# A change to a kernel

A Trainium2 kernel in raw Bass. Each change is traced through the code before it is run; then its result is given, and at the end why.

## The inputs

From the reference program:

~~~python
D_MODEL = 1024
BATCH = 1
SEQ = 256
DEPTH = 2
CHUNK = 64
MEM_LEN = 256
N_MIXERS = 2
N_A = (DEPTH + 1) // 2
N_B = DEPTH // 2
D_LRU = D_MODEL // 2
LRU_BLOCKS = 8
LRU_BLK = D_LRU // LRU_BLOCKS
CONV_WIDTH = 4
LRU_C = 8.0
FOX_HEADS = 8
FOX_HD = 64
FOX_WIDTH = FOX_HEADS * FOX_HD
Q_BLOCK = 128
XA_HEADS = 4
XA_HD = 128
XA_WIDTH = XA_HEADS * XA_HD
D_FF = 4 * D_MODEL
EPS = 1e-6
NEG_INF = -1e30
HG_HEADS = 4
HG_DIM = 128
HG_WIDTH = HG_HEADS * HG_DIM
HG_CHUNK = 64
NSA_HEADS = 8
NSA_KV_HEADS = 2
NSA_GROUP = NSA_HEADS // NSA_KV_HEADS
NSA_DIM = 64
NSA_WIDTH = NSA_HEADS * NSA_DIM
NSA_KV_WIDTH = NSA_KV_HEADS * NSA_DIM
CMP_LEN = 32
CMP_STRIDE = 16
CMP_HIDDEN = 256
SLC_LEN = 64
SLC_TOP = 16
SLC_QBLOCK = 32
WINDOW = 512
SWA_QBLOCK = 128
N_BRANCH = 3
MIX_WIDTH = HG_WIDTH + NSA_WIDTH
D_FF_2 = ((8 * D_MODEL + 3 * 256 - 1) // (3 * 256)) * 256
ROPE_THETA = 10000.0
RMS_EPS = 1e-6
NEG = -1e30
FORCED_SCORE = 1e9
IN_WIDTH = sum(IN_SPLITS)
_drawn_inputs = setup_inputs
def setup_inputs(seed=0):
    out = dict(first_inputs(seed))
    for name, value in second_inputs(seed + 1).items():
        if name != "x":
            out[name + "_2"] = value
    return out
def setup_inputs(seed=0):
    import zlib
    import numpy as np
    out = dict(_drawn_inputs(seed))
    spreads = {}
    factors = {'norm_mem': 7.459,
     'xa_q_gain': 8.0,
     'xa_k_gain': 8.0,
     'b_rgate': 31.944,
     'b_igate': 26.403,
     'fox_q_gain': 8.0,
     'fox_k_gain': 8.0,
     'hg_lb_logits_2': 28.389,
     'hg_gnorm_2': 12.535,
     'q_gain_2': 8.0,
     'k_gain_2': 8.0,
     'cmp_pe_k_2': 8.0,
     'cmp_pe_v_2': 12.547,
     'b_forget': 30.8,
     'norm_ffn_2': 6.295}
    for name, (base, spread) in spreads.items():
        noise = np.random.default_rng([zlib.crc32(name.encode()), seed]).standard_normal(out[name].shape)
        drawn = base * np.exp(spread * noise) if base else spread * noise
        out[name] = __import__('jax').numpy.asarray(drawn.astype(out[name].dtype))
    for name, factor in factors.items():
        out[name] = (out[name] * factor).astype(out[name].dtype)
    return out
~~~

## The kernel

This version passes the check below. Parts that the changes do not touch are left out, as marked.

~~~python
from contextlib import ExitStack
import concourse.bass as bass
import numpy as np
from concourse import mybir
ACT = mybir.ActivationFunctionType
ALU = mybir.AluOpType
AX = mybir.AxisListType
F32 = mybir.dt.float32
F32R = mybir.dt.float32r
U32 = mybir.dt.uint32
P = 128
T = 256
# ... lines 13 to 17 left out
BLK = 512
UNIT = 1024
NRAW = 8
NSPLIT = 4
AHEAD = NSPLIT - 1
# ... lines 23 to 28 left out
NCMP = (T - 32) // 16 + 1
LEVELS = 8
# ... lines 31 to 52 left out
def bc(ap, axis, n):
    v = ap.unsqueeze(axis)
    shape = list(v.shape)
    shape[axis] = n
    return v.broadcast_to(shape)
class Fill:
    def __init__(self, bank, turn):
        self.bank, self.turn, self.pos, self.need = bank, turn, None, None
def program(nc, a):
    ctx = ExitStack()
    with ctx:
# ... lines 64 to 70 left out
        XT = (XT2[:, :, 0, :], XT2[:, :, 1, :])
        with nc.sbuf_tensor("mixf", [P, 2 * KT * T], F32) as mixf:
# ... lines 73 to 88 left out
        def slot(i, w):
            return scr[:, i * SLOT:i * SLOT + w]
# ... lines 91 to 101 left out
        def sm(name, w):
            if name not in small_at:
                at = sum(v for _, v in small_at.values())
                assert at + w <= NSMALL, name
                small_at[name] = (at, w)
            at, w0 = small_at[name]
            assert w0 == w, name
            return small[:, at:at + w]
# ... lines 110 to 114 left out
        bank_full = [sem(f"bank_full{i}") for i in range(8)]
# ... lines 116 to 118 left out
        def ev(name):
            if name not in events:
                events[name] = sem("ev_" + name)
            return events[name]
        counts = {}
        def chain(eng, name, ins):
            counts[name] = counts.get(name, 0) + 1
            ins.then_inc(ev(name), 1)
            eng.wait_ge(ev(name), counts[name])
# ... lines 128 to 141 left out
        fills = {}
# ... lines 143 to 167 left out
        cvals, cpT, chrep = mixf[:, 2048:2560], mixf[:, 2560:2816], mixf[:, 2048:2048 + 16 * NCMP]
# ... lines 169 to 175 left out
        def _(pe):
# ... lines 177 to 181 left out
            def close(name, ins):
                f = fills[name]
                ins.then_inc(bank_full[f.bank], 1)
                f.pos = state["used"] + 1 if state["pos"] else 1 - AHEAD
                f.need = state["pos"]
            def read_out(name):
                pe.wait_ge(bank_free[fills[name].bank], fills[name].turn)
            def unit(src, nk, pooled=False):
# ... lines 190 to 199 left out
                hi = whi[:, g % NSPLIT, 0:nk * w].rearrange("p (k n) -> p k n", k=nk)
# ... lines 201 to 209 left out
            def tok(pair):
                return lambda k, tt: (pair[0][:, k, tt * P:(tt + 1) * P], pair[1][:, k, tt * P:(tt + 1) * P])
            def linear(names, banks, srcs, nk, lhs, k0=0, kn=None, opened=True, closed=True, behind=None):
                kn = len(srcs) * nk if kn is None else kn
                outs = [PS[fills[n].bank] if not opened else fill(n, b) for n, b in zip(names, banks)]
                for i, src in enumerate(srcs):
                    g, hi, lo, w = unit(src, nk)
# ... lines 217 to 228 left out
            def by_feature(names, banks, srcs, wide, behind=None):
                outs = [fill(n, b) for n, b in zip(names, banks)]
                for i, src in enumerate(srcs):
                    g, hi, lo, w = unit(src, 2)
# ... lines 233 to 254 left out
            def by_token(groups, between, after=False):
                held = []
                for tt in range(TT):
                    n = 0
                    for names, banks, srcs, nk, lhs, opened, closed in groups:
                        kn = len(srcs) * nk
                        for i, src in enumerate(srcs):
# ... lines 262 to 265 left out
                            g, hi, lo, w = held[n]
# ... lines 267 to 278 left out
            def by_tile(names, banks, srcs, lhs):
                outs = [fill(n, b) for n, b in zip(names, banks)]
                for i, src in enumerate(srcs):
                    g, hi, lo, w = unit(src, 2)
# ... lines 283 to 291 left out
            def windows_by_unit(kv, flat):
                name = f"ch{L}.{kv}"
                out = fill(name, kv)
                for u in range(4):
                    g, hi, lo, w = unit(a[f"w_w{L}"][4 * kv + u], 4)
# ... lines 297 to 303 left out
            def feature_pairs(name, banks, srcs, behind):
                outs = [fill(f"{name}.{f}", b) for f, b in enumerate(banks)]
                for i, src in enumerate(srcs):
                    g, hi, lo, w = unit(src, 2)
# ... lines 308 to 321 left out
            def turn(name, bank, tiles):
                out = fill(name, bank)
                at = 0
                for t in tiles:
                    p, f = t.shape
                    m = pe.transpose(out[0:f, at:at + p], t, ident[0:p, 0:p])
                    at += P
                close(name, m)
# ... lines 330 to 401 left out
            def block_of(name, w, j, lhs, banks, behind=None):
                linear([f"{name}.0", f"{name}.1"], banks, [a[w][4 * j + u] for u in range(4)], 2, lhs, behind=behind)
# ... lines 404 to 543 left out
            for n in ("fq", "fk"):
                for tt in range(TT):
                    for half in range(2):
                        read_out(f"{n}T.{tt}.{half}")
            for tt in range(TT):
                read_out(f"v.{tt}")
            pe.wait_ge(ev("masked"), 1)
            def mem_values(u):
                linear(["mv1.0", "mv1.1"], [2, 3], [a["w_kv1"][4 + u]], 2, tok(MX), 2 * u, KT, opened=(u == 0))
            attend(["fa", "ma1"], {
# ... lines 554 to 556 left out
                "ma1": mem_spec(1)}, {**{1 + u: (lambda u=u: mem_values(u)) for u in (0, 2, 3)},
                                      2: lambda: (mem_values(1), mem_queries(1)), 5: lambda: (mem_keys(1), mem_ready(1)),
                                      9: lambda: [(read_out(f"fa.o{tt}"), out_rows("fo", tt, 0)) for tt in range(TT)]})
            out_proj(1, "w_o1", 5, lambda: [read_out(f"fo.{tt}") for tt in range(TT)],
                     lambda tt: (read_out(f"ma1.o{tt}"), out_rows("mo1", tt, 512)), "mo1")
            mlp(1, "w_m1", "w_n1", MLP_BLOCKS, 4, True, 5)
            for L in (2, 3):
# ... lines 564 to 566 left out
                def cmp_turned():
                    for tt in range(TT):
                        read_out(f"A{L}.{tt}")
# ... lines 570 to 576 stand in the diff
                            read_out(f"hq{L}.1")
# ... lines 578 to 606 stand in the diff
                    out = fill(f"ho{L}.{tt}", 7)
                    for h in range(4):
                        o = out[:, h * P:(h + 1) * P]
# ... lines 610 to 614 left out
                def ch_turned():
                    read_out(f"ch{L}.0")
                    read_out(f"ch{L}.1")
                    turn(f"chT{L}", 6, [chid[0:2 * NCMP, j * P:(j + 1) * P] for j in range(4)])
                def cmp_keys_values():
                    pe.wait_ge(ev("chrep"), i + 1)
                    chT = sm("chT", 4 * 2 * NCMP).rearrange("p (j n) -> p j n", j=4)
                    rep_ = chrep.rearrange("p (m n) -> p m n", m=2)
                    out = fill(f"kvc{L}", 6)
                    for m_ in range(2):
                        pe.matmul(out[0:2 * NCMP, 0:64], chT[:, m_, :], w2c[:, i, 0, m_, :], start=(m_ == 0), stop=(m_ == 1))
                    for m_ in range(2):
                        mm = pe.matmul(out[0:8 * NCMP, 64:128], rep_[:, m_, :], w2c[:, i, 1, m_, :],
                                       start=(m_ == 0), stop=(m_ == 1))
                    close(f"kvc{L}", mm)
                def cmp_keys_turned():
                    pe.wait_ge(ev("kcr"), i + 1)
                    turn(f"kcT{L}", 6, [sm("kcr", 64)[0:2 * NCMP, :]])
                def cmp_scores(tt):
# ... lines 634 to 636 left out
                    kcT = sm("kcT", 2 * NCMP)
                    for h in range(8):
                        g, at = h // 4, (tt * 8 + h) * NCMP
                        m = pe.matmul(PS[3][:, at:at + NCMP], q_head(h)[0:64, tt * P:(tt + 1) * P],
                                      kcT[0:64, g * NCMP:(g + 1) * NCMP], start=True, stop=True)
                    if tt == 1:
                        close(f"cs{L}", m)
                def cmp_probs():
                    pe.wait_ge(ev("cprobs"), i + 1)
                    turn(f"cpT{L}", 6, [sm("cp", 16 * NCMP)[:, tt * 8 * NCMP:(tt + 1) * 8 * NCMP] for tt in range(TT)])
                def cmp_out(tt):
                    if tt == 0:
                        pe.wait_ge(ev("cvals"), i + 1)
                        read_out(f"cpT{L}")
                    out = fill(f"co{L}.{tt}", 3)
                    for half in range(2):
                        at = slice(half * T, (half + 1) * T)
                        m = pe.matmul(out[:, at], cpT[0:8 * NCMP, tt * P:(tt + 1) * P], cvals[0:8 * NCMP, at],
                                      start=True, stop=True)
                    close(f"co{L}.{tt}", m)
# ... lines 657 to 660 left out
                def hgrn_read():
                    for tt in range(TT):
                        read_out(f"hr{L}.{tt}")
                flat = tuple(h[:, :, :, :].rearrange("p a b c -> p (a b c)") for h in HT)
# ... lines 665 to 675 stand in the diff
                        pe.wait_ge(ev("zrow"), 2 * i + (1 if g == 2 else 2))
                        for tt in range(TT):
                            tiles = ([slot(6, 1024)[:, tt * BLK + (4 * g + j) * 64:tt * BLK + (4 * g + j + 1) * 64]
                                      for j in range(4)] if g < 2 else
                                     [slot(11, 512)[:, ty * T + tt * P + h * 64:ty * T + tt * P + (h + 1) * 64]
                                      for ty in range(2) for h in range(2)])
                            turn(f"zT{L}.{tt}.{g}", (6, 3)[tt], tiles)
# ... lines 683 to 697 stand in the diff
                pe.wait_ge(ev("masked"), L)
                attend([f"sl{L}", f"sw{L}"], {
# ... lines 700 to 702 left out
                               [2, 2]),
                    f"sw{L}": (64, 64, q_head,
# ... lines 705 to 720 stand in the diff
                    out_rows(f"nr{L}", 1, 512)
                hgrn_read()
                out_half(L, f"w_o{L}", 0, {0: lambda: (read_out(f"co{L}.0"), out_rows(f"nr{L}", 0, 512)), 1: last_rows})
                for tt in range(TT):
                    read_out(f"nr{L}.{tt}")
                out_half(L, f"w_o{L}", 1)
                block_by_token(f"out{L}.1", f"w_o{L}", 1, tok(MX), [2, 3], {(1, 3): lambda: turn_norm(k + 1, 0)})
# ... lines 728 to 745 left out
        def _(act):
            st = {"g": 0, "hi": 0}
            def splits(n):
                while st["g"] < min(n, len(units)):
                    g = st["g"]
                    w = units[g].shape[1]
                    act.wait_ge(landed[g % NRAW], 16 * (g // NRAW + 1))
                    if g >= NSPLIT:
                        act.wait_ge(unit_used, g - NSPLIT + 1)
                    act.activation(whi[:, g % NSPLIT, 0:w], raw[:, g % NRAW, 0:w], ACT.Copy).then_inc(split_hi, 1)
                    st["g"] += 1
            def full(name):
                f = fills[name]
                splits(f.pos + AHEAD)
                act.wait_ge(bank_full[f.bank], f.turn)
# ... lines 761 to 763 left out
            def copy_out(name, dst, src=None):
                ps = full(name)
                free(name, act.activation(dst, ps[:, :] if src is None else src(ps), ACT.Copy))
            def hi(name, dst, n=4, w=P, scale=1.0):
# ... lines 768 to 770 left out
            def mask_in(n):
                f = fills[f"n{n}.0.0"]
                act.wait_ge(bank_full[f.bank], f.turn)
# ... lines 774 to 781 left out
            def soft(tags, between):
# ... lines 783 to 868 left out
            for tt in range(TT):
                act.wait_ge(ev("memin"), 32)
                act.wait_ge(bank_full[fills["n0.1.1"].bank], fills["n0.1.1"].turn)
# ... lines 872 to 923 left out
            def norm_x(rows, lastturn, k):
                for tt in range(TT):
                    for nb in range(2):
# ... lines 927 to 929 left out
                        if tt == 0 and nb == 0:
                            f = fills[lastturn]
                            act.wait_ge(bank_full[f.bank], f.turn)
# ... lines 933 to 939 left out
            for tt in range(TT):
                act.wait_ge(ev("memin"), 64)
                act.wait_ge(bank_full[fills["n3.1.1"].bank], fills["n3.1.1"].turn)
# ... lines 943 to 970 left out
            for L in (2, 3):
# ... lines 972 to 990 left out
                kk = pairs_.rearrange("p (kv g t) -> p kv g t", kv=2, g=2)
# ... lines 992 to 1007 left out
                def queries_in():
                    for b in range(2):
                        ps = full(f"hq{L}.{b}")
                        act.activation(slot(8, 1024)[:, b * BLK:(b + 1) * BLK], ps[:, :], ACT.Tanh,
                                       scale=0.5).then_inc(ev("hqt"), 1)
                def turned_in(groups):
                    for g in groups:
                        for tt in range(TT):
                            dst = (qT_lo, qT_hi, kT_)[g].rearrange("p (h t) -> p h t", h=4)
                            copy_out(f"zT{L}.{tt}.{g}", dst[0:64, :, tt * P:(tt + 1) * P],
                                     lambda ps: ps[0:64, :].rearrange("p (h t) -> p h t", h=4))
                def hidden_in(kv):
                    ps = full(f"ch{L}.{kv}")
                    act.activation(chid[0:2 * NCMP, kv * 256:(kv + 1) * 256], ps[0:2 * NCMP, 0:256], ACT.Tanh,
# ... lines 1022 to 1034 stand in the diff
                        sm("chT", 4 * 2 * NCMP).rearrange("p (j n) -> p j n", j=4),
                        ps[:, :].rearrange("p (j n) -> p j n", j=4)[:, :, 0:2 * NCMP], ACT.Copy, scale=0.5))
                def values_in():
                    for tt in range(TT):
                        copy_out(f"hi{L}.{tt}", slot(4, 1024)[:, tt * BLK:(tt + 1) * BLK])
                def cmp_exps():
                    act.wait_ge(ev("cd"), i + 1)
                    act.activation(sm("cp", 16 * NCMP), sm("cp", 16 * NCMP), ACT.Exp).then_inc(ev("cexp"), 1)
                def cmp_in():
                    ps = full(f"kvc{L}")
                    act.activation(sm("kc", 64)[0:2 * NCMP, :], ps[0:2 * NCMP, 0:64], ACT.Copy)
                    free(f"kvc{L}", act.activation(sm("vc", 64)[0:8 * NCMP, :], ps[0:8 * NCMP, 64:128], ACT.Copy))
                def hgrn_in(tt):
                    ps = full(f"ho{L}.{tt}")
                    act.activation(slot(8, 1024)[:, tt * BLK:(tt + 1) * BLK], ps[:, :], ACT.Square).then_inc(ev("hosq"), 1)
                    copy_out(f"ho{L}.{tt}", slot(9, 1024)[:, tt * BLK:(tt + 1) * BLK])
                def gates_in():
                    for tt in (1, 0):
                        ps = full(f"hg{L}.{tt}")
                        act.activation(slot(5, 1024)[:, tt * BLK:(tt + 1) * BLK], ps[:, :], ACT.Tanh,
                                       scale=0.5).then_inc(ev("hgt"), 1)
                def rows_hi(n, tt):
                    if n == "hr":
                        hi(f"hr{L}.{tt}", MX[0][:, 0:4, tt * P:(tt + 1) * P], scale=sm("gncol", 2)[:, i:i + 1])
# ... lines 1059 to 1069 stand in the diff
                norm_x(f"out{L}", f"nr{L}.1", k + 1)
                mlp_side(L, FFN_BLOCKS, 2, False)
            splits(len(units))
        @block.gpsimd
        def _(pool):
# ... lines 1075 to 1079 left out
            def rstd(src, n, width, event=None, over=1.0):
                chain(pool, "p_chain", pool.tensor_scalar(src, src, 1.0 / width / over ** 2, EPS / over ** 2, ALU.mult, ALU.add))
                m = pool.tensor_tensor(src, src, powc[0:src.shape[0], 0:n], ALU.pow)
                if event:
                    m.then_inc(ev(event), 1)
                else:
                    chain(pool, "p_chain", m)
            def norm(k):
                for tt in range(TT):
                    s0, s1 = sm("ssq", 4)[:, 2 * tt:2 * tt + 1], sm("ssq", 4)[:, 2 * tt + 1:2 * tt + 2]
                    pool.wait_ge(ev("ssq"), 4 * k + 2 * tt + 1)
                    chain(pool, "p_chain", pool.tensor_scalar(s0, s0, 1.0 / D, EPS, ALU.mult, ALU.add))
                    pool.wait_ge(ev("ssq"), 4 * k + 2 * tt + 2)
                    chain(pool, "p_chain", pool.tensor_scalar(s1, s1, 1.0 / D, s0, ALU.mult, ALU.add))
                    pool.tensor_tensor(s1, s1, powc[:, 0:1], ALU.pow).then_inc(ev("rstd"), 1)
# ... lines 1095 to 1128 left out
                chain(pool, "p_chain", pool.tensor_tensor(dst, src, bc(r, 2, d), ALU.mult))
                return pool.tensor_tensor(dst, dst, bc(g, 1, n), ALU.mult)
            def mem_norms(i, kk):
                c = MEM[i]
                headnorm(slot(c["xq"], 1024), 8, P, "cqm", kk, lambda: (taken(f"xq{i}.0"), taken(f"xq{i}.1")))
                headnorm(slot(c["mk"], 1024), 8, P, "rk8", kk + 1,
                         lambda: (taken(f"mk{i}.0"), taken(f"mk{i}.1"), pool.wait_ge(ev("hrstd"), kk + 1)))
                pool.wait_ge(ev("hrstd"), kk + 2)
                g = sm("gqk", P)
                chain(pool, "p_chain", pool.tensor_tensor(g, rg(f"xaq{i}"), rg(f"xak{i}"), ALU.mult))
# ... lines 1139 to 1155 left out
            chain(pool, "p_chain", pool.tensor_tensor(g[:, 0:64], rg("foxq"), rg("foxk"), ALU.mult))
# ... lines 1157 to 1161 left out
            chain(pool, "p_chain", pool.tensor_scalar(sm("rq16", 16), sm("rq16", 16), 0.125, None, ALU.mult))
            pool.tensor_tensor(qa[:, :, 0:64], q, bc(sm("rq16", 16), 2, 64), ALU.mult).then_inc(ev("qaug"), 1)
# ... lines 1164 to 1167 left out
            def rope_tables(L):
                f = fills[f"out{L - 1}.1.1"]
                pool.wait_ge(bank_full[f.bank], f.turn)
                cos, sin = (cst(n).rearrange("p (t d) -> p t d", t=2) for n in ("cos", "sin"))
                chain(pool, "p_chain", pool.tensor_scalar(nsin, cst("sin"), -1.0, None, ALU.mult))
                minus = nsin.rearrange("p (t d) -> p t d", t=2)
                for ty, g in enumerate((rg(f"q{L}"), rg(f"k{L}", 64, 64), rg(f"k{L}", 128, 64))):
                    A, B = (t[:, ty * P:(ty + 1) * P].rearrange("p (t s d) -> p t s d", t=2, s=2) for t in (rope_a, rope_b))
                    pool.tensor_tensor(A, bc(cos, 2, 2), bc(g.rearrange("p (s d) -> p s d", s=2), 1, 2), ALU.mult)
                    pool.tensor_tensor(B[:, :, 0, :], minus, bc(g[:, 32:64], 1, 2), ALU.mult)
                    m = pool.tensor_tensor(B[:, :, 1, :], sin, bc(g[:, 0:32], 1, 2), ALU.mult)
                m.then_inc(ev("tabs"), 1)
            rope_tables(2)
# ... lines 1181 to 1192 stand in the diff
                    taken(f"kvc{L}")
                    pool.tensor_tensor(kt_[0:n30, :], kc[0:n30, :], kc[0:n30, :], ALU.mult).then_inc(ev("kcsq"), 1)
                    pool.wait_ge(ev("kcsum"), i + 1)
                    rstd(sm("rkc", 1)[0:n30, :], 1, 64)
                    chain(pool, "p_chain", pool.tensor_scalar(kc[0:n30, :], kc[0:n30, :], sm("rkc", 1)[0:n30, :], None, ALU.mult))
                    chain(pool, "p_chain", pool.tensor_tensor(kc[0:n30, :], kc[0:n30, :], rg(f"k{L}", 0, 64)[0:n30, :], ALU.mult))
# ... lines 1199 to 1202 left out
                    pool.tensor_tensor(kt_[0:n30, 0:32], x2, s_, ALU.mult)
                    pool.tensor_tensor(kr[0:n30, 32:64], x2, c_, ALU.mult)
# ... lines 1205 to 1224 stand in the diff
                norm(7 + 2 * i)
                if L == 2:
                    rope_tables(3)
        @block.vector
        def _(dve):
            st = {"g": 0, "hi": 0}
            def splits(n):
                while st["g"] < min(n, st.get("cap", len(units)), len(units)):
                    g = st["g"]
                    st["g"] += 1
                    if g in pool_units:
                        continue
                    w = units[g].shape[1]
                    dve.wait_ge(split_hi, g + 1)
                    dve.tensor_tensor(wlo[:, g % NSPLIT, 0:w], raw[:, g % NRAW, 0:w],
                                      whi[:, g % NSPLIT, 0:w].bitcast(F32), ALU.subtract).then_inc(split_lo, 1)
            def full(name, further=NSPLIT):
                f = fills[name]
                splits(min(f.pos + AHEAD, f.need + further))
                dve.wait_ge(bank_full[f.bank], f.turn)
# ... lines 1245 to 1249 left out
            def lo(name, pair, sl, n=4, further=NSPLIT, scale=None):
                st["hi"] += 1
                ps = full(name, further)
                dve.wait_ge(turn_hi, st["hi"])
# ... lines 1254 to 1259 left out
            def norm_rows(k, tt, src):
                dve.wait_ge(ev("rstd"), 2 * k + tt + 1)
# ... lines 1262 to 1289 left out
            def hsums(dst, src, after=None):
# ... lines 1291 to 1294 left out
                dve.tensor_reduce(dst, src, AX.X, ALU.add).then_inc(ev("hsum"), 1)
            def hq(n, hd):
                return hrow[:, :, :].rearrange("p a b -> p (a b)")[:, 0:n * hd].rearrange("p (n d) -> p n d", d=hd)
            def soft(tags, between):
# ... lines 1299 to 1309 left out
                        m = dve.tensor_tensor(nm, mx, sm("cq", 16)[:, c:c + nh], ALU.mult)
# ... lines 1311 to 1326 left out
            def step(ins):
                chain(dve, "v_chain", ins)
# ... lines 1329 to 1338 left out
            def mlp_side(L, blocks, kts, squared, acts):
# ... lines 1340 to 1357 left out
                for j in range(1, blocks):
# ... lines 1359 to 1384 left out
                    dve.wait_ge(turn_hi, st["hi"])
# ... lines 1386 to 1400 left out
            for tt in range(TT):
                norm_rows(0, tt, x[:, tt, :])
                dve.wait_ge(bank_free[fills["gcol"].bank], fills["gcol"].turn)
                for h in range(2):
# ... lines 1405 to 1407 left out
                    dve.wait_ge(turn_hi, st["hi"])
# ... lines 1409 to 1521 left out
            hsums(sm("rq16", 16), hq(16, 64), "q.1")
            hsums(sm("rk16", 16), hq(16, 64), "k.1")
            x1 = ["fa", "ma1"]
            soft(x1, {1: lambda: hsums(sm("cqm", 8), hq(8, P)),
                      3: lambda: (hsums(sm("rk8", 8), hq(8, P)), rows_out(x1, "fa", 0, xn[:, 0, 0:512])),
# ... lines 1527 to 1535 left out
            for L in (2, 3):
# ... lines 1537 to 1540 left out
                if L == 2:
                    dve.memset(A4, 0.5)
                    step(dve.memset(B4, 0.5))
                else:
                    dve.tensor_tensor(A4, cg("lb", 4, 4), cg("lb", 0, 4), ALU.subtract).then_inc(ev("lbd"), 1)
                    dve.wait_ge(ev("lbt"), 1)
# ... lines 1547 to 1553 stand in the diff
                    dve.wait_ge(bank_free[fills[name].bank], fills[name].turn)
                step(dve.tensor_tensor(slot(5, P), rg(f"gn{L}"), ident, ALU.mult))
                step(dve.tensor_reduce(sm("gncol", 2)[:, i:i + 1], slot(5, P), AX.X, ALU.add))
# ... lines 1557 to 1560 left out
                kk = pairs_.rearrange("p (kv g t) -> p kv g t", kv=2, g=2)
                W = windows_.rearrange("p (kv c) -> p kv c", kv=2)
                for kv in range(2):
                    dst = W[:, kv, 0:512].rearrange("p (j c) -> p j c", j=16)[:, :, 0:n30].rearrange("p j (g n) -> p j g n", g=2)
                    pe_ = cg(f"pe{L}", 16 * kv, 16)
                    for half in range(2):
                        at = slice(8 * half, 8 * half + 8)
                        src = kk[:, kv, :, 8 * half:8 * half + 8 * NCMP].rearrange("p g (n j) -> p j g n", j=8)
                        m = dve.tensor_tensor(dst[:, at], src, bc(bc(pe_[:, at], 2, 2), 3, NCMP), ALU.add)
                m.then_inc(ev("xc"), 1)
                def windows_lo():
                    splits(fills[f"hf{L}.0"].pos)
# ... lines 1573 to 1580 left out
                dve.tensor_reduce(sm("rk8k", 8), slot(10, 512).rearrange("p (n d) -> p n d", d=64), AX.X,
                                  ALU.add).then_inc(ev("ksum"), 1)
                dve.wait_ge(ev("ngt"), 2 * (i + 1))
                step(dve.tensor_scalar(sm("ng", 48), sm("ng", 48), 0.5, 0.5, ALU.mult, ALU.add))
# ... lines 1585 to 1589 left out
                for ty, (s_, lo_) in enumerate(((2, 256), (3, 0))):
                    rows = slot(s_, 1024).rearrange("p (t c) -> p t c", t=2)[:, :, lo_:lo_ + P].rearrange(
                        "p t (h d) -> p t h d", h=2)
                    m = dve.tensor_tensor(heads(Kn[:, ty * T:(ty + 1) * T]), rows, bc(rk[:, ty], 3, 64), ALU.mult)
                step(m)
# ... lines 1595 to 1597 left out
                dve.tensor_tensor(Zk, kn, bc(Ka, 2, 2), ALU.mult)
                dve.tensor_tensor(Tk[:, :, :, 0:32], kn[:, :, :, 32:64], bc(Kb[:, :, 0:32], 2, 2), ALU.mult)
                step(dve.tensor_tensor(Tk[:, :, :, 32:64], kn[:, :, :, 0:32], bc(Kb[:, :, 32:64], 2, 2), ALU.mult))
                dve.tensor_tensor(slot(11, 1024)[:, 0:512], slot(11, 1024)[:, 0:512], slot(11, 1024)[:, 512:1024],
                                  ALU.add).then_inc(ev("zrow"), 1)
                def decays():
                    for b in range(2):
                        freed(f"hf{L}.{b}")
                    for h in range(4):
# ... lines 1607 to 1613 stand in the diff
                        dve.wait_ge(ev("hqt"), 2 * i + b + 1)
                        q = Q[:, b * BLK:(b + 1) * BLK]
                        free(f"hq{L}.{b}", dve.scalar_tensor_tensor(q, q, 1.0, ps[:, :], ALU.add, ALU.mult), True)
                AT = slot(10, 1024).rearrange("p (g q) -> p g q", g=8)
                def take(l):
                    ps = full(f"lev{L}.{l}")
                    f = fills[f"lev{L}.{l - 1}" if l > 1 else f"lev{L}.0.1"]
                    dve.wait_ge(bank_free[f.bank], f.turn)
                    if l == LEVELS:
                        free(f"lev{L}.{l}", dve.tensor_copy(AX_, ps[:, :]))
                        return
                    m_ = 1 << (l - 1)
                    out = AT.rearrange("p g (n two m) -> p g n two m", two=2, m=m_)[:, :, :, 1, :]
                    msk = bc(cst("hmask", 64 * (l - 1), 64).bitcast(U32).rearrange("p (n m) -> p n m", m=m_), 1, 8)
                    data = ps[:, :].rearrange("p (g n m) -> p g n m", g=8, m=m_)
                    free(f"lev{L}.{l}", dve.copy_predicated(out, msk, data))
                def diagonal(tt):
                    ps = full(f"lev{L}.0.{tt}")
                    free(f"lev{L}.0.{tt}", dve.tensor_tensor(
# ... lines 1633 to 1650 stand in the diff
                    c_ = chid[0:n30, kv * 256:(kv + 1) * 256]
                    free(f"ch{L}.{kv}", dve.scalar_tensor_tensor(c_, c_, 1.0, ps[0:n30, 0:256], ALU.add, ALU.mult))
                def cmp_values():
                    freed(f"chT{L}")
                    chT = sm("chT", 4 * n30).rearrange("p (j g n) -> p j g n", j=4, g=2)
                    rep_ = chrep.rearrange("p (m g r n) -> p m g r n", m=2, g=2, r=4)
                    for m_ in range(2):
                        m = dve.tensor_copy(rep_[:, m_], bc(chT[:, 2 + m_], 2, 4))
                    m.then_inc(ev("chrep"), 1)
                def key_sums():
                    splits(fills[f"kvc{L}"].pos + AHEAD)
                    dve.wait_ge(ev("kcsq"), i + 1)
                    dve.tensor_reduce(sm("rkc", 1)[0:n30, :], sm("kct", 64)[0:n30, :], AX.X, ALU.add).then_inc(ev("kcsum"), 1)
                n120 = 8 * NCMP
                def cmp_values_in():
                    freed(f"kvc{L}")
                    dve.tensor_tensor(cvals[0:n120, :].rearrange("p (h d) -> p h d", h=8),
                                      bc(sm("vc", 64)[0:n120, :], 1, 8), bc(cst("bd")[0:n120, :], 2, 64),
                                      ALU.mult).then_inc(ev("cvals"), 1)
                cp = sm("cp", 16 * NCMP)
                cth = cp.rearrange("p (t h n) -> p t h n", t=2, h=8)
                cv = cp.rearrange("p (h n) -> p h n", n=NCMP)
                def cmp_scores():
                    ps = full(f"cs{L}")
                    free(f"cs{L}", dve.tensor_tensor(cth, ps[:, 0:2 * n120].rearrange("p (t h n) -> p t h n", t=2, h=8),
                                                     bc(cst("cadd").rearrange("p (t n) -> p t n", t=2), 2, 8), ALU.add), True)
                    m16 = sm("cmax", 16)
                    step(dve.tensor_reduce(m16, cv, AX.X, ALU.max))
                    step(dve.tensor_tensor(cv, cv, bc(m16, 2, NCMP), ALU.subtract))
                    dve.tensor_tensor(cv, cv, bc(sm("cq", 16), 2, NCMP), ALU.mult).then_inc(ev("cd"), 1)
                ng = sm("ng", 48).rearrange("p (t h b) -> p t h b", t=2, b=3)
                ng0 = sm("ng", 48).rearrange("p (c b) -> p c b", b=3)[:, :, 0]
                def cmp_probs():
                    dve.wait_ge(ev("cexp"), i + 1)
                    m16 = sm("cinv", 16)
                    step(dve.tensor_reduce(m16, cv, AX.X, ALU.add))
                    step(dve.reciprocal(m16, m16))
                    step(dve.tensor_tensor(m16, m16, ng0, ALU.mult))
                    step(dve.tensor_tensor(cth, cth, bc(cst("cmul").rearrange("p (t n) -> p t n", t=2), 2, 8), ALU.mult))
                    dve.tensor_tensor(cv, cv, bc(m16, 2, NCMP), ALU.mult).then_inc(ev("cprobs"), 1)
                sg, ho = slot(5, 1024), slot(9, 1024)
                def gates():
                    for n, tt in enumerate((1, 0)):
                        ps = full(f"hg{L}.{tt}")
                        dve.wait_ge(ev("hgt"), 2 * i + n + 1)
                        g_ = sg[:, tt * BLK:(tt + 1) * BLK]
                        free(f"hg{L}.{tt}", dve.scalar_tensor_tensor(g_, g_, 1.0, ps[:, :], ALU.add, ALU.mult), True)
                def hgrn_sums(tt):
                    splits(fills[f"ho{L}.{tt}"].pos + AHEAD)
                    dve.wait_ge(ev("hosq"), 2 * i + tt + 1)
                    m = dve.tensor_reduce(sm("rho", 8)[:, 4 * tt:4 * tt + 4],
                                          slot(8, 1024)[:, tt * BLK:(tt + 1) * BLK].rearrange("p (h d) -> p h d", h=4),
                                          AX.X, ALU.add)
                    if tt == 1:
                        m.then_inc(ev("hosum"), 1)
# ... lines 1706 to 1716 left out
                def branch(b, tt):
# ... lines 1718 to 1722 left out
                    free(f"{tag}.o{tt}", dve.tensor_tensor(t_.rearrange("p (h d) -> p h d", h=8),
                                                           ps[:, :].rearrange("p (h d) -> p h d", h=8),
                                                           bc(r, 2, 64), ALU.mult), True)
                    if b == 2:
                        m = dve.tensor_tensor(dst, dst, t_, ALU.add)
                        if tt == 0:
                            step(m)
# ... lines 1730 to 1735 left out
                def rows_lo(n, tt):
                    if n == "hr":
                        lo(f"hr{L}.{tt}", MX, lambda t: t[:, 0:4, tt * P:(tt + 1) * P], scale=sm("gncol", 2)[:, i:i + 1])
# ... lines 1739 to 1749 stand in the diff
                dve.tensor_reduce(sm("cq", 16), hq(16, 64), AX.X, ALU.add).then_inc(ev("qsum"), 1)
                q_, Zq, Tq = heads(slot(4, 1024)), heads(slot(6, 1024)), heads(slot(5, 1024))
                dve.tensor_tensor(Zq, q_, bc(Ra[:, 0], 2, 8), ALU.mult)
# ... lines 1753 to 1769 stand in the diff
                branch(2, 1)
                for tt in range(TT):
# ... lines 1772 to 1781 left out
def _constants():
# ... lines 1783 to 1805 left out
    lev = np.zeros((P, 7, 64))
# ... lines 1807 to 1851 left out
    for L in (2, 3):
# ... lines 1853 to 1873 left out
~~~

## The check

Each version is built for the chip and then run in the instruction-level simulator with its race detector on. The run must end, and the outputs must be finite and agree with the reference within bounds. A version can fail by a data race, a semaphore race, a deadlock, NaN or inf, wrong values, a read of memory that it has not written, or a refusal by the build. The simulator fills memory that was never written with NaN and refuses most reads of bytes that still belong to an earlier tile.

## Change 1, to the kernel above

~~~diff
--- before.py
+++ after.py
@@ -570,7 +570,7 @@
                     turn(f"cT{L}", 6, [slot(2, 1024)[:, tt * BLK + kv * P:tt * BLK + (kv + 1) * P]
                                        for kv in range(2) for tt in range(TT)])
                 def level(l, half=0):
-                    q, kk, X = slot(8, 1024), slot(1, 1024), slot(9, 1024)
+                    q, KS, QF = slot(8, 1024), slot(1, 1024), slot(9, 1024)
                     name = f"lev{L}.{l}"
                     if l == 0:
                         if half == 0:
@@ -578,29 +578,31 @@
                         out = fill(f"{name}.{half}", 7)
                         for h in range(4):
                             c = h * T + half * P
-                            m = pe.matmul(out[:, h * P:(h + 1) * P], kk[:, c:c + P], q[:, c:c + P], start=True, stop=True)
+                            m = pe.matmul(out[:, h * P:(h + 1) * P], KS[:, c:c + P], q[:, c:c + P], start=True, stop=True)
                         close(f"{name}.{half}", m)
                         return
                     pe.wait_ge(ev("xlev"), 8 * i + l)
                     out = fill(name, 7)
                     if l == LEVELS:
                         for h in range(4):
-                            m = pe.matmul(out[:, h * P:(h + 1) * P], X[:, h * T:h * T + P],
-                                          X[:, h * T + P:(h + 1) * T], start=True, stop=True)
+                            m = pe.matmul(out[:, h * P:(h + 1) * P], KS[:, h * T:h * T + P],
+                                          QF[:, h * T + P:(h + 1) * T], start=True, stop=True)
                         close(name, m)
                         return
                     s = 1 << (l - 1)
                     for tt in range(TT):
                         for h in range(4):
                             c = h * T + tt * P
-                            q2 = X[:, c:c + P].rearrange("p (n two m) -> p n two m", two=2, m=s)[:, :, 1, :]
-                            m = pe.matmul(out[:, (tt * 4 + h) * 64:(tt * 4 + h + 1) * 64], X[:, c:c + P], q2,
+                            q2 = QF[:, c:c + P].rearrange("p (n two m) -> p n two m", two=2, m=s)[:, :, 1, :]
+                            m = pe.matmul(out[:, (tt * 4 + h) * 64:(tt * 4 + h + 1) * 64], KS[:, c:c + P], q2,
                                           start=True, stop=True)
                     close(name, m)
                 def hgrn_out(tt):
                     if tt == 0:
                         for t in range(TT):
                             read_out(f"hi{L}.{t}")
+                        read_out(f"lev{L}.{LEVELS - 1}")
+                    else:
                         read_out(f"lev{L}.{LEVELS}")
                     AT = slot(10, 1024).rearrange("p (t h q) -> p t h q", t=2, h=4)
                     vr = slot(4, 1024)
@@ -665,11 +667,11 @@
                 def side():
                     yield from windows_by_unit(0, flat)
                     yield from windows_by_unit(1, flat)
-                    yield from by_tile([f"hi{L}.0", f"hi{L}.1"], (0, 1), [a[w][16 + u] for u in range(4)], tok(XT))
+                    yield from by_tile([f"hi{L}.0", f"hi{L}.1"], (0, 3), [a[w][16 + u] for u in range(4)], tok(XT))
                     yield from by_tile([f"hg{L}.0", f"hg{L}.1"], (0, 1), [a[w][20 + u] for u in range(4)], tok(XT))
                 tiles_left = side()
                 def weave(n, s):
-                    if s < 2:
+                    if s < 2 or n in (0, 1, 3, 5):
                         next(tiles_left, None)
                 def rows_turned(groups):
                     for g in groups:
@@ -683,15 +685,10 @@
                 block_by_token(f"A{L}", w, 2, tok(XT), [0, 1], after_norm(k), True)
                 linear([f"B{L}.0", f"B{L}.1"], [2, 3], [a[f"w_d{L}"][u] for u in range(4)], 2, tok(XT), behind={1: cmp_turned})
                 feature_pairs(f"hf{L}", (4, 5), [a[w][u] for u in range(4)], {})
-                feature_pairs(f"hq{L}", (0, 1), [a[w][4 + u] for u in range(4)], {2: lambda: rows_turned((2,))})
-                block_of(f"nq{L}", w, 3, tok(XT), [2, 3], {1: lambda: level(0, 0), 2: lambda: level(0, 1), 3: lambda: level(1)})
+                block_of(f"nq{L}", w, 3, tok(XT), [2, 3], {2: lambda: rows_turned((2,))})
+                feature_pairs(f"hq{L}", (0, 1), [a[w][4 + u] for u in range(4)],
+                              {2: lambda: rows_turned((0,)), 3: lambda: rows_turned((1,))})
                 pe.wait_ge(ev("xclo"), i + 1)
-                next(tiles_left)
-                next(tiles_left)
-                level(2)
-                next(tiles_left)
-                next(tiles_left)
-                rows_turned((0, 1))
                 for tt in range(TT):
                     for g in range(3):
                         read_out(f"zT{L}.{tt}.{g}")
@@ -705,16 +702,13 @@
                                lambda h: kT_[:, (2 + h // 4) * T:(3 + h // 4) * T],
                                lambda h, t: slot(3, 1024)[:, t * BLK + 128 + (h // 4) * 64:t * BLK + 192 + (h // 4) * 64],
                                [2, 2])},
-                    {(0, 1): lambda: level(3),
-                     (1, 1): lambda: level(4),
-                     (2, 1): lambda: level(5), (2, 2): ch_turned,
-                     (3, 1): lambda: level(6), (3, 2): cmp_keys_values,
-                     (4, 1): lambda: level(7),
-                     (5, 1): lambda: level(8),
-                     (6, 2): lambda: (cmp_keys_turned(), hgrn_out(0)),
-                     7: lambda: cmp_scores(0), (7, 1): lambda: cmp_scores(1), (7, 2): lambda: hgrn_out(1),
-                     (9, 2): cmp_probs,
-                     (10, 1): lambda: cmp_out(0), (10, 2): lambda: cmp_out(1),
+                    {(0, 1): lambda: level(0, 0), (0, 2): lambda: level(0, 1),
+                     (1, 1): lambda: level(1), (2, 1): lambda: level(2), (3, 1): lambda: level(3), (4, 1): lambda: level(4),
+                     5: lambda: level(5), (5, 2): lambda: level(6), (6, 2): lambda: (level(7), cmp_keys_turned()),
+                     (7, 1): lambda: (level(8), cmp_scores(0)), (7, 2): lambda: cmp_scores(1),
+                     (3, 2): ch_turned, (4, 2): cmp_keys_values,
+                     8: lambda: hgrn_out(0), (8, 2): lambda: hgrn_out(1),
+                     10: cmp_probs, (10, 2): lambda: cmp_out(0), 11: lambda: cmp_out(1),
                      12: hgrn_rows}, (6, 6), weave)
                 def last_rows():
                     pe.wait_ge(ev("nrow"), i + 1)
@@ -1022,13 +1016,12 @@
                                    scale=0.5).then_inc(ev("cht"), 1)
                 first_in()
                 turned_in((2,))
-                queries_in()
                 for tt in range(TT):
                     ps = full(f"nq{L}.{tt}")
                     act.activation(hrow[:, tt, :], ps[:, :], ACT.Square).then_inc(ev("sqq"), 1)
                     copy_out(f"nq{L}.{tt}", slot(4, 1024)[:, tt * BLK:(tt + 1) * BLK])
-                hidden_in(0)
                 turned_in((0, 1))
+                queries_in()
                 def ch_in():
                     ps = full(f"chT{L}")
                     free(f"chT{L}", act.activation(
@@ -1059,11 +1052,11 @@
                     else:
                         hi(f"nr{L}.{tt}", MX[0][:, 4:8, tt * P:(tt + 1) * P])
                 soft([f"sl{L}", f"sw{L}"],
-                     {2: lambda: hidden_in(1), 3: ch_in, 4: cmp_in, 6: values_in,
-                      7: lambda: (copy_out(f"kcT{L}", sm("kcT", 2 * NCMP)[0:64, :], lambda ps: ps[0:64, 0:2 * NCMP]), hgrn_in(0)),
-                      8: lambda: hgrn_in(1),
-                      9: cmp_exps,
-                      10: lambda: (gates_in(), copy_out(f"cpT{L}", cpT[0:8 * NCMP, :], lambda ps: ps[0:8 * NCMP, 0:T]))})
+                     {2: lambda: hidden_in(0), 3: lambda: hidden_in(1), 4: ch_in, 5: cmp_in, 6: values_in,
+                      7: lambda: copy_out(f"kcT{L}", sm("kcT", 2 * NCMP)[0:64, :], lambda ps: ps[0:64, 0:2 * NCMP]),
+                      8: lambda: hgrn_in(0),
+                      9: lambda: (cmp_exps(), hgrn_in(1)),
+                      10: lambda: (copy_out(f"cpT{L}", cpT[0:8 * NCMP, :], lambda ps: ps[0:8 * NCMP, 0:T]), gates_in())})
                 for n in ("hr", "nr"):
                     for tt in range(TT):
                         rows_hi(n, tt)
@@ -1181,12 +1174,13 @@
             for L in (2, 3):
                 i = L - 2
                 norm(6 + 2 * i)
-                F, S = slot(0, 1024), slot(7, 1024)
                 f = fills[f"n{6 + 2 * i}.1.1"]
                 pool.wait_ge(bank_full[f.bank], f.turn)
                 pool.memset(windows_, 0.0).then_inc(ev("wzero"), 1)
                 pool.wait_ge(ev("ksum"), i + 1)
                 rstd(sm("rk8k", 8), 8, 64, "krstd")
+                pool.wait_ge(ev("qsum"), i + 1)
+                rstd(sm("cq", 16), 16, 64, "qrstd", 0.125)
                 def cmp_key_rows():
                     n30 = 2 * NCMP
                     kc, kt_ = sm("kc", 64), sm("kct", 64)
@@ -1205,20 +1199,6 @@
                     chain(pool, "p_chain", pool.tensor_tensor(kt_[0:n30, 32:64], x1, s_, ALU.mult))
                     pool.tensor_tensor(kr[0:n30, 0:32], kr[0:n30, 0:32], kt_[0:n30, 0:32], ALU.subtract)
                     pool.tensor_tensor(kr[0:n30, 32:64], kr[0:n30, 32:64], kt_[0:n30, 32:64], ALU.add).then_inc(ev("kcr"), 1)
-                pool.wait_ge(ev("hfk"), i + 1)
-                pool.memset(S, 1.0).then_inc(ev("lev"), 1)
-                for l in range(1, LEVELS):
-                    m_ = 1 << (l - 1)
-                    Fv = F.rearrange("p (n two m) -> p n two m", two=2, m=m_)
-                    Sv = S.rearrange("p (n two m) -> p n two m", two=2, m=m_)
-                    tot = Fv[:, :, 1, m_ - 1]
-                    lastf = Fv[:, :, 0, m_ - 1]
-                    pool.wait_ge(ev("xlev"), 8 * i + l)
-                    chain(pool, "p_chain", pool.tensor_tensor(Sv[:, :, 0, :], Sv[:, :, 0, :], bc(tot, 2, m_), ALU.mult))
-                    pool.tensor_tensor(Fv[:, :, 1, :], Fv[:, :, 1, :], bc(lastf, 2, m_), ALU.mult).then_inc(ev("lev"), 1)
-                    if l == 2:
-                        pool.wait_ge(ev("qsum"), i + 1)
-                        rstd(sm("cq", 16), 16, 64, "qrstd", 0.125)
                 cmp_key_rows()
                 pool.wait_ge(ev("hosum"), i + 1)
                 rstd(sm("rho", 8), 8, P, "horstd", 0.5)
@@ -1547,7 +1527,10 @@
                     step(dve.tensor_scalar(A4, A4, 0.5, 0.5, ALU.mult, ALU.add))
                     step(dve.tensor_scalar(B4, A4, -0.5, 0.5, ALU.mult, ALU.add))
                     step(dve.tensor_tensor(A4, A4, B4, ALU.add))
-                F, K, S, Q, X = slot(0, 1024), slot(1, 1024), slot(7, 1024), slot(8, 1024), slot(9, 1024)
+                F, KS, S, Q, QF = slot(0, 1024), slot(1, 1024), slot(7, 1024), slot(8, 1024), slot(9, 1024)
+                decay_of = {1: F}
+                for l in range(2, LEVELS):
+                    decay_of[l] = S[:, 1024 - (2048 >> (l - 1)):1024 - (1024 >> (l - 1))]
                 n30 = 2 * NCMP
                 def freed(name):
                     splits(fills[name].pos + AHEAD)
@@ -1607,7 +1590,7 @@
                         m = dve.tensor_scalar(F[:, h * T:(h + 1) * T], S[:, h * T:(h + 1) * T], B4[:, h:h + 1],
                                               A4[:, h:h + 1], ALU.mult, ALU.add)
                     step(m)
-                    dve.tensor_scalar(K, F, -0.5, 0.5, ALU.mult, ALU.add).then_inc(ev("hfk"), 1)
+                    step(dve.tensor_scalar(KS, F, -0.5, 0.5, ALU.mult, ALU.add))
                 def queries():
                     for b in range(2):
                         ps = full(f"hq{L}.{b}")
@@ -1633,18 +1616,24 @@
                         AT[:, 4 * tt:4 * tt + 4, :], ps[:, :].rearrange("p (h q) -> p h q", h=4),
                         bc(ident, 1, 4), ALU.mult))
                 def advance(l):
-                    if l > 1:
-                        f = fills[f"lev{L}.{l - 1}"]
-                        splits(f.pos + AHEAD)
-                        dve.wait_ge(bank_full[f.bank], f.turn)
+                    if l == 1:
+                        dve.tensor_tensor(QF, Q, F, ALU.mult).then_inc(ev("xlev"), 1)
+                        return
+                    f = fills[f"lev{L}.{l - 1}"]
+                    splits(f.pos + AHEAD)
+                    dve.wait_ge(bank_full[f.bank], f.turn)
                     if l <= LEVELS:
-                        m_ = 1 << (l - 1)
+                        m_ = 1 << (l - 2)
                         v = lambda t: t.rearrange("p (n two m) -> p n two m", two=2, m=m_)
-                        dve.wait_ge(ev("lev"), 8 * i + l)
-                        dve.tensor_tensor(v(X)[:, :, 0, :], v(K)[:, :, 0, :], v(S)[:, :, 0, :], ALU.mult)
-                        dve.tensor_tensor(v(X)[:, :, 1, :], v(Q)[:, :, 1, :], v(F)[:, :, 1, :], ALU.mult).then_inc(ev("xlev"), 1)
-                    if l > 1:
-                        take(l - 1)
+                        G = decay_of[l - 1].rearrange("p (n two) -> p n two", two=2)
+                        if l > 2:
+                            dve.wait_ge(ev("decay_of"), (LEVELS - 2) * i + l - 2)
+                        dve.tensor_tensor(v(KS)[:, :, 0, :], v(KS)[:, :, 0, :], bc(G[:, :, 1], 2, m_), ALU.mult)
+                        dve.tensor_tensor(v(QF)[:, :, 1, :], v(QF)[:, :, 1, :], bc(G[:, :, 0], 2, m_),
+                                          ALU.mult).then_inc(ev("xlev"), 1)
+                    take(l - 1)
+                    if l < LEVELS:
+                        dve.tensor_tensor(decay_of[l], G[:, :, 0], G[:, :, 1], ALU.mult).then_inc(ev("decay_of"), 1)
                 def ch_silu(kv):
                     ps = full(f"ch{L}.{kv}")
                     dve.wait_ge(ev("cht"), 2 * i + kv + 1)
@@ -1739,11 +1728,6 @@
                     else:
                         lo(f"nr{L}.{tt}", MX, lambda t: t[:, 4:8, tt * P:(tt + 1) * P])
                 decays()
-                queries()
-                advance(1)
-                diagonal(0)
-                diagonal(1)
-                advance(2)
                 freed(f"nq{L}.0")
                 freed(f"nq{L}.1")
                 dve.wait_ge(ev("sqq"), 2 * (i + 1))
@@ -1753,17 +1737,18 @@
                 dve.tensor_tensor(Tq[:, :, :, 0:32], q_[:, :, :, 32:64], bc(Rb[:, 0, :, 0:32], 2, 8), ALU.mult)
                 step(dve.tensor_tensor(Tq[:, :, :, 32:64], q_[:, :, :, 0:32], bc(Rb[:, 0, :, 32:64], 2, 8), ALU.mult))
                 dve.tensor_tensor(slot(6, 1024), slot(6, 1024), slot(5, 1024), ALU.add).then_inc(ev("zrow"), 1)
-                ch_silu(0)
+                queries()
                 dve.wait_ge(ev("qrstd"), i + 1)
-                soft(tags, {0: lambda: advance(3), 1: lambda: advance(4),
-                            2: lambda: (advance(5), ch_silu(1)),
-                            3: lambda: (branch(1, 0), advance(6), cmp_values()),
-                            4: lambda: (advance(7), key_sums(), cmp_values_in()),
-                            5: lambda: advance(8), 6: lambda: advance(9),
-                            7: lambda: branch(1, 1),
-                            8: lambda: (cmp_scores(), hgrn_sums(0)),
-                            9: lambda: (branch(2, 0), cmp_probs(), hgrn_sums(1)),
-                            10: gates,
+                soft(tags, {0: lambda: (advance(1), diagonal(0)), 1: lambda: (diagonal(1), advance(2)),
+                            2: lambda: (advance(3), ch_silu(0)),
+                            3: lambda: (branch(1, 0), advance(4), ch_silu(1)),
+                            4: lambda: (advance(5), cmp_values()),
+                            5: lambda: (advance(6), key_sums(), cmp_values_in()),
+                            6: lambda: advance(7),
+                            7: lambda: (branch(1, 1), advance(8)),
+                            8: lambda: (cmp_scores(), advance(9)),
+                            9: lambda: (branch(2, 0), cmp_probs(), hgrn_sums(0)),
+                            10: lambda: (hgrn_sums(1), gates()),
                             11: lambda: (hgrn_rows(), cmp_add(0), cmp_add(1))})
                 for tt in range(TT):
                     rows_lo("hr", tt)
~~~

### Trace

1. Hunks in order.
- PE `level`: `X`/`kk` become `KS` (slot 1) and `QF` (slot 9); bank 7; waits on `xlev`.
- `hgrn_out`: tt 0 reads out lev7, tt 1 reads out lev8.
- `side`: hi.1 moves from bank 1 to bank 3; `weave` now also lets `s` = 2 through for n in 0, 1, 3, 5.
- PE order: nq before hq, four `next(tiles_left)` removed, levels moved into `attend`.
- ACT: `queries_in` after `turned_in((0, 1))`; callbacks shifted.
- Pool: level loop, `hfk` wait and `lev` increments removed; `qrstd` earlier.
- DVE: `decay_of` slices of S (slot 7), new `advance`, event `decay_of`, callbacks shifted.

2. Arithmetic of levels. `advance(1)` makes QF = Q·F; KS = K. Level 1 (s=1) pairs an even key with an odd query: q·f(t)·k(t-1), the right decay. `advance(2)`: m_=1, G = F as [P,512,2]; even KS times the odd F, odd QF times the even F. A key then decays to the end of its pair and a query from the start of its pair, which is what s=2 needs. `decay_of[2]` = product of each pair, 512 wide.

3. Slice bounds. l=2: S[0:512]. l=3: S[512:768]. l=4: S[768:896]. l=7: 1024-32=992 to 1024-16=1008, 16 wide. `advance(8)` has m_=64, v(KS) has 8 groups, G of 16 gives 8 pairs. Shapes agree, slices are disjoint. Level 8 takes keys 0:128 and queries 128:256 of each head, with 128-blocks already combined. At l=9 `G` is undefined, but `l < LEVELS` is false, so it is never used.

4. Does `decay_of` count right? `advance(2)`..`advance(7)` increment six times per layer; the wait is 6i+l-2. L=2: l=3 waits 1, l=8 waits 6. L=3: l=3 waits 7. Each has its producer earlier on DVE. The only increments are DVE's, so no other one can meet them.

5. In-place updates against PE. `advance(l)` writes KS and QF after `dve.wait_ge(bank_full[f.bank], f.turn)` for lev(l-1). Does that cover level 0, which also reads KS and q? Level 0 is issued on PE before level 1, and the Trainium skill's TensorE page states that MATMULs start and complete in program order, so lev1 full covers it. Conversely level l waits `xlev` 8i+l; the increment is on the QF write, which follows the KS write. The DVE queue is strict FIFO by the same page, and eight increments per layer match 8i+l.

6. DVE read-after-write, which the Vector page says is unsafe without a semaphore. F and KS are written through `step`. `decay_of` has its event. KS and QF from the previous advance: the intervening `bank_full` wait follows PE's `xlev` wait, so the write has completed. S is read in `decays` and overwritten in `advance(2)`, with `step(m)` between. Q is written in `queries` through `free(..., True)`; the body of `free` is left out, so whether it waits is not printed; the qrstd wait and the soft work lie between it and `advance(1)`.

7. Removed waits. `hfk` and `lev` producers and consumers printed are all removed together: pool waited `hfk`, DVE waited `lev`; neither remains. Level 0 needs KS and q: `read_out(f"hq{L}.1")` waits the release of hq.1, which DVE issues after the `step` on KS.

8. Order nq, hq. `rows_turned((0,))` inside hq waits zrow 2i+2. On DVE that comes after nq's release, `sqq` and the Zq/Tq writes, and before `queries()`, so it does not need hq. ACT does `turned_in((0, 1))` before `queries_in`. Pool's qsum comes before those row writes. No cycle. Slot 4 is read for Zq/Tq before zrow, and `values_in` overwrites it much later.

9. Side units. With one yield per unit for windows and eight for each `by_tile` (bodies left out, but this matches the callbacks), and no third call of `weave` at n=0, n=0 takes 2, n=1 takes 3, n=2 takes 2, n=3 takes 3: ch.0 closes at (1,1), ch.1 at (3,0). ACT `hidden_in` at 2 and 3 and `ch_silu` at 2 and 3 follow. hi starts at (3,1), when ch.0 is released in DVE's 2 but ch.1 only in DVE's 3; that is why hi.1 takes bank 3. hi ends at (6,0), hg starts at (6,1), the same places as in the earlier version.

10. Is bank 3 free for hi.1? Its earlier holder is zT.1.1, read out before `attend`. The next is cs at (7,1), after ACT's `values_in` at 6. Then co after DVE's `cmp_scores`. Turns follow the order of the PE stream.

11. Cross waits in the loop. DVE 0 waits lev0.0, issued at (0,1); DVE 1 waits lev0.1 (0,2) and lev1 (1,1); level 1 needs `xlev` from DVE 0. DVE 2 waits level 2 at (2,1), which needs DVE 1; DVE 4 waits level 4 (4,1), which needs DVE 3. Level 5 at 5 needs DVE 4; level 6 at (5,2) needs `advance(6)` of DVE 5, which waits level 5. Level 7 (6,2) needs DVE 6; level 8 (7,1) needs DVE 7. Earlier, DVE n waited only for PE n-1, now for (n,1) up to n=4. Would PE before (n,1) need DVE work after callback n? The bodies of `attend` and `soft` are left out; no printed line shows such a need.

12. hgrn_out(0) at 8 fills bank 7, whose last holder is lev8, released by DVE 8's `advance(9)` after `cmp_scores`, which waits cs closed at (7,2). ACT 8 then reads ho.0; (8,2) refills bank 7 after that; ACT 9 and DVE 10 follow. `hgrn_in` writes slots 8 and 9: ho.0 full implies level 8 done with QF, and q was last read at level 0 and `advance(1)`.

13. Compressed path. ch_turned (3,2) after `ch_silu(1)`; `ch_in` ACT 4; chrep DVE 4 and kvc (4,2); `cmp_in` ACT 5; pool kcsq, then DVE 5 `key_sums`; kcr by (6,2); kcT at ACT 7; cs; `cmp_exps` ACT 9 after cd of DVE 8; cprobs DVE 9; PE 10; cpT copied by ACT 10; co (10,2). cvals overlays chrep, but is written after kvc is freed. Pool reaches `hosum` after `cmp_key_rows`, with hosum from DVE 10 and `hgrn_rows` at 11.

14. Operands: all new DVE ones are same-partition SBUF views of slots; PE reads slots as before. No PSUM second input, no new bytes read unwritten.

15. Weighing: no fault follows from the printed lines. The remaining risk is a cycle inside the unprinted loops (step 11). The riskiest new access is the in-place write of KS and QF while PE may read them, closed by `dve.wait_ge(bank_full[f.bank], f.turn)`. Forecast: the version passes.

Verdict before the run: it passes the check (chance of passing: 71 in 100).

### Result

The version deadlocked.

~~~text
DeadlockException: Deadlock detected!
simulate(): machine quiescent with 51 timeline(s) still parked — deadlock:
  core 0 I-10030: parked on SemWait { wait: SyncWait { sync_type: semaphore, id: 115, ant_name: Some("bank_full3"), wait_mode: sem_ge_imm, wait_value: Some(17), wait_reg: None }, receive_overhead_ns: 8 }
  core 0 I-11506: parked on SemWait { wait: SyncWait { sync_type: semaphore, id: 200, ant_name: Some("ev_qsum"), wait_mode: sem_ge_imm, wait_value: Some(1), wait_reg: None }, receive_overhead_ns: 35 }
[cut]
~~~

## Trying a fix

Step 8 checked events but not banks. The change hangs `rows_turned((2,))` on unit 2 of `nq`, whose `[2, 3]` banks are both opened at the start of `linear`. For tt 1 the turn fills bank 3, `(6, 3)[tt]`, so PE waits for the release of `nq2.1`. That release must follow a close which comes only after unit 3, on the same PE: PE waits for itself. ACT does `turned_in((2,))` before it reads `nq`, so `bank_full3` at 17 is likely its wait for `zT2.1.2`. DVE stops in `freed`, and Pool's wait for `ev_qsum` at 1 (i = 0) follows. The turn has to run while no group holds bank 3, and before `nq`, as ACT's order asks. Between `hf` and `nq` does both. The turns inside `hq` are sound: that group holds banks 0 and 1.

~~~diff
--- before.py
+++ after.py
@@ -686,5 +686,6 @@
                 linear([f"B{L}.0", f"B{L}.1"], [2, 3], [a[f"w_d{L}"][u] for u in range(4)], 2, tok(XT), behind={1: cmp_turned})
                 feature_pairs(f"hf{L}", (4, 5), [a[w][u] for u in range(4)], {})
-                block_of(f"nq{L}", w, 3, tok(XT), [2, 3], {2: lambda: rows_turned((2,))})
+                rows_turned((2,))
+                block_of(f"nq{L}", w, 3, tok(XT), [2, 3])
                 feature_pairs(f"hq{L}", (0, 1), [a[w][4 + u] for u in range(4)],
                               {2: lambda: rows_turned((0,)), 3: lambda: rows_turned((1,))})
~~~

Bank 3 then passes from `B.1` to `zT.1.2`, to `nq.1` and to the turns of groups 0 and 1, each released by ACT in that order. The first `zrow` of a layer precedes `decays` and needs nothing of `nq`, and `windows_lo` splits only up to `hf`, so the new wait should end. The remaining risk is a second cycle inside the left-out bodies of `attend` and `soft`, above all `hgrn_out(0)` at 8 against `advance(9)` in DVE's 8. Chance of passing: 74 in 100.

The patched version passed the check.

The run confirms that the deadlock is gone; the patched version was not run on a chip. The patch cures the fault. It gives up placing the group 2 turns behind `nq` units. "The turn has to run while no group holds bank 3, and before `nq`" is too strong: that holds only while `(6, 3)[tt]` stays, and this bank choice is another place to mend. "Only after unit 3" and `B.1` "released by ACT" rest on left-out lines.

## Why change 1 failed

The deciding rule is that the turns of one bank are taken in order, so a second fill waits until the first has been closed and read. The body of `fill`, which would hold that wait, is left out. The rule is taken from `Fill`, which keeps a bank and a turn, and from `read_out`, which waits for that turn on `bank_free`; the reported wait on `bank_full3` and the passing patch agree with it. Before the change the same `(6, 3)` was safe because `rows_turned((2,))` stood behind `hq`, in banks 0 and 1, with `nq` opened later. A chip would hang as well (not run), since its engines wait on the same semaphores.

The trace in hindsight. Step 8 went wrong. It closed with "No cycle" after checking the order of `zrow`, `sqq` and `qsum`, ACT's order and slot 4, and never asked which banks were open when `rows_turned((2,))` ran inside `nq`. Its account of ACT covers `turned_in((0, 1))` but passes over `turned_in((2,))`, which ACT runs before it reads `nq`. Step 10 did look at bank 3, but only from hi.1 onward: "Its earlier holder is zT.1.1". It did not examine the earlier fills of that bank. Step 15's "no fault follows from the printed lines" is false as well, since the two bank lists that collide are printed.

Listing the holders of each bank across the changed calls shows the fault: `[2, 3]` in the call of `block_of`, against `(6, 3)[tt]` in the callback passed to that same call. `outs` in `linear` takes both fills before its loop over the units. The patched version keeps both bank lists and separates the two in time.

Step 9 is also wrong where it says "the same places as in the earlier version". On its own counts hi began at (2,0) and ended at (5,1) in the passing kernel, against (3,1) and (6,0) after the change, and hg's start moved from (6,0) to (6,1).

To carry over. When a callback is moved into another PE accumulation block, compare every PSUM bank it fills with the banks that block has opened and not yet closed; a shared bank makes the queue wait on its own later instruction.
